# A change to a kernel

A Trainium2 kernel in raw Bass. Each change is traced through the code before it is run; then its result is given, and at the end why.

## The inputs

From the reference program:

~~~python
D_MODEL = 1024
BATCH = 1
SEQ = 1024
DEPTH = 2
GRID_W = 64
Q_BLOCK = 128
HEAD_DIM = 64
EPS = 1e-6
ROPE_THETA = 10000.0
A_HEADS = 8
A_KV_HEADS = 2
A_GROUPS = A_HEADS // A_KV_HEADS
A_Q = A_HEADS * HEAD_DIM
A_KV = A_KV_HEADS * HEAD_DIM
A_OUT = A_Q
B_HEADS = 8
B_NOPE = 64
B_ROPE = 32
B_V = 64
B_Q_LORA = 256
B_KV_LORA = 128
B_OUT = B_HEADS * B_V
C_HEADS = 16
C_KV_HEADS = 4
C_GROUPS = C_HEADS // C_KV_HEADS
C_Q = C_HEADS * HEAD_DIM
C_KV = C_KV_HEADS * HEAD_DIM
WINDOW = 128
EVEN_IN = A_Q + 2 * A_KV + A_OUT + B_Q_LORA + B_KV_LORA + B_ROPE + B_OUT
EVEN_MIX = A_OUT + B_OUT
ODD_IN = C_Q + 2 * C_KV + C_Q
ODD_MIX = C_Q
N_EVEN = (DEPTH + 1) // 2
N_ODD = DEPTH // 2
DEPTH_2 = 1
CHUNK = 64
D_MIX = D_MODEL
D_LRU = D_MIX // 2
LRU_BLOCKS = 8
LRU_BLOCK = D_LRU // LRU_BLOCKS
CONV_WIDTH = 4
LRU_C = 8.0
GLA_HEADS = 4
GLA_DV = (D_MIX - D_LRU) // GLA_HEADS
GLA_DK = GLA_DV // 2
GLA_K = GLA_HEADS * GLA_DK
GLA_V = GLA_HEADS * GLA_DV
GATE_RANK = 16
GATE_TAU = 16.0
def setup_inputs(seed=0):
    out = dict(first_inputs(seed))
    for name, value in second_inputs(seed + 1).items():
        if name != "x":
            out[name + "_2"] = value
    return out
def setup_inputs(seed=0):
    import zlib
    import numpy as np
    out = dict(_drawn_inputs(seed))
    spreads = {}
    factors = {'norm_w': 8.0,
     'a_q_norm': 8.0,
     'a_k_norm': 8.0,
     'b_q_lora_norm': 8.0,
     'b_kv_lora_norm': 8.0,
     'c_sink': 8.0,
     'norm1_2': 2.899,
     'lru_ba_2': 36.326,
     'lru_bi_2': 32.542,
     'gla_b_alpha_2': 8.0,
     'gla_norm_2': 6.818,
     'norm2_2': 4.29,
     'final_norm_2': 7.767,
     'conv_b_2': 3.217}
    for name, (base, spread) in spreads.items():
        noise = np.random.default_rng([zlib.crc32(name.encode()), seed]).standard_normal(out[name].shape)
        drawn = base * np.exp(spread * noise) if base else spread * noise
        out[name] = __import__('jax').numpy.asarray(drawn.astype(out[name].dtype))
    for name, factor in factors.items():
        out[name] = (out[name] * factor).astype(out[name].dtype)
    return out
~~~

## The kernel

This version passes the check below. Parts that the changes do not touch are left out, as marked.

~~~python
from contextlib import ExitStack
import numpy as np
import concourse.bass as bass
from concourse import mybir
F32 = mybir.dt.float32
F32R = mybir.dt.float32r
ALU = mybir.AluOpType
ACT = mybir.ActivationFunctionType
AX_X = mybir.AxisListType.X
P = 128
SEQ = 1024
DM = 1024
TT = SEQ // P
DT = DM // P
HALF = 512
HD = 64
# ... lines 17 to 19 left out
A_HEADS, A_KV = 8, 2
# ... lines 21 to 55 left out
    at = angles(tok, B_ROPE)
# ... lines 57 to 65 left out
    at, where = 0, {}
# ... lines 67 to 70 left out
class Signal:
    def __init__(self, sem, known):
        self.sem, self.known, self.n, self.values = sem, known, 0, {}
    def up(self, *key, by=1):
        self.n += by
        self.values[key] = self.n
        return self.sem, by
    def landed(self, *key):
        return self.up(*key, by=16)
    def at(self, *key):
        return self.sem, (1 if self.known is None else self.known[key])
    def all_so_far(self):
        return self.sem, self.n
    def steps(self, *names):
        return [Step(self, name) for name in names]
# ... lines 86 to 88 left out
    def up(self, *key):
        return self.chain.up(self.name, *key)
    def at(self, *key):
        return self.chain.at(self.name, *key)
def rows(i, n=P):
    return slice(i * n, (i + 1) * n)
def halves(h):
    return slice(h * HALF, (h + 1) * HALF)
def build(nc, d, where, known):
# ... lines 98 to 100 left out
    def signal(name):
        signals[name] = Signal(ctx.enter_context(nc.semaphore(name)), known[name] if known else None)
        return signals[name]
    BASE = 16512
    def place(name, kb, shape, dt=F32):
        return nc.alloc_sbuf_tensor_at(name, shape, dt, offset=BASE + int(kb * 1024))
# ... lines 107 to 109 left out
    ps = ctx.enter_context(nc.psum_tensor("ps", [P, 8, HALF], F32))
    def pair(b, r=slice(0, P)):
        return ps[r, b:b + 2, :].rearrange("p b n -> p (b n)")
# ... lines 113 to 123 left out
    NM, RS, RI, MX, ES = (place(n, 1.53125 + 0.03125 * i, [P, 4]) for i, n in enumerate(("NM", "RS", "RI", "MX", "ES")))
# ... lines 125 to 127 left out
    IDENT = place("IDENT", 2.0625, [P, P])
# ... lines 129 to 131 left out
    X = place("X", 3, [P, DT, SEQ])
    SQX = place("SQX", 35, [P, 3, SEQ])
    MIX = place("MIX", 79.5, [P, DT, SEQ])
# ... lines 135 to 187 left out
    def act_evict(t, dst, func=ACT.Copy, scale=1.0):
        act.wait_ge(*w_used.at(t))
        act.activation(dst, pair(2 * (t % 2), slice(0, tiles[t].m)), func, scale=scale).then_inc(*ev_act.up(t))
# ... lines 191 to 242 left out
    def pe_token_sums(n, bank, buffer=SQX, summed=sq_summed):
# ... lines 244 to 250 left out
    def dve_inverse_root(n, sums, out):
        dve.tensor_scalar(MS[:, :], sums, 1.0 / DM, EPS, ALU.mult, ALU.add).then_inc(*ms_made.up(n))
        dve.wait_ge(*sr_made.at(n))
        dve.reciprocal(out[:, :], SR[:, :]).then_inc(*rc_made.up(n))
    def dve_spread(n, rc):
        dve.wait_ge(*rc_made.at(n))
        dve.tensor_copy(SQX[:, 0, :].rearrange("p (t n) -> p t n", t=TT),
                        rc[:, :].unsqueeze(2).to_broadcast([P, TT, P])).then_inc(*spread_made.up(n))
    def pe_spread(n):
        pe.wait_ge(*spread_made.at(n))
        for t in range(TT):
            last = pe.transpose(pair(6)[:, rows(t)], SQX[:, 0, rows(t)], IDENT[:, :])
# ... lines 263 to 283 left out
    def act_split_mix(n):
        for f in range(DT):
            act.activation(HH[:, f, :], MIX[:, f, :], ACT.Copy).then_inc(*m_high.up(n, f))
    def dve_split_mix(n):
        for f in range(DT):
            dve.wait_ge(*m_high.at(n, f))
            dve.tensor_tensor(HL[:, f, :], MIX[:, f, :], HH[:, f, :].bitcast(F32), ALU.subtract).then_inc(*m_low.up(n, f))
# ... lines 291 to 372 left out
    def sp_start():
        sp.dma_start(IDENT[:, :], const("ident")).then_inc(*ident_in.landed())
# ... lines 375 to 380 left out
    def pe_start():
        pe.wait_ge(*ident_in.at())
        pe.wait_ge(*packs_in.at(len(packs) - 1))
        pe.transpose(ps[:, 0, 0:P], PACKA[:, :], IDENT[:, :])
        pe.transpose(ps[:, 0, P:2 * P], PACKB[:, :], IDENT[:, :]).then_inc(*packs_turned.up())
        pe.wait_ge(*x_in.at())
        for f in range(DT):
# ... lines 388 to 391 left out
            for t in range(TT):
                last = pe.transpose(pair(2 * (f % 2))[:, rows(t)], XIN[:, t, rows(f)], IDENT[:, :])
# ... lines 394 to 445 left out
    def act_even_gates():
        act_high(EVEN_GATES[0])
        act_normalize(0, MOD[:, 0:8])
        def evict(i, t):
            act_evict(t, MIX[:, i // 2 + 4 * (i % 2), :], ACT.Silu)
# ... lines 451 to 457 left out
    def dve_even_gates():
        dve_normalize(0, GS[:, 0, :], MOD[:, 0:8])
        dve.tensor_scalar(QKG[:, 0:4], col["a_q_norm"].to_broadcast([P, 4]), HD ** -0.5, None, ALU.mult)
# ... lines 461 to 477 left out
    rope_mm, rope_turned = signal("rope_pe").steps("mm", "turned")
    rope_copied, rope_sr = signal("rope_act").steps("copied", "sr")
    rope_ms, rope_rc, rope_spread, rope_parts, rope_added, rope_done = signal("rope_dve").steps(
        "ms", "rc", "spread", "parts", "added", "done")
    va_turned, va_copied, krs_high, krs_low = signal("va_turned"), signal("va_copied"), signal("krs_high"), signal("krs_low")
    lat_summed, lat_turned = signal("lat_pe").steps("summed", "turned")
    lat_copied, lat_sr, lat_high = signal("lat_act").steps("copied", "sr", "high")
    lat_ms, lat_rc, lat_spread, lat_scaled, lat_low = signal("lat_dve").steps("ms", "rc", "spread", "scaled", "low")
# ... lines 486 to 495 left out
    def act_rope_copy(t, r, gain, rows_=slice(0, P), square=True, G=None):
# ... lines 497 to 503 left out
    def pe_rope_swap(t, r, swap, rows_=slice(0, P), G=None):
# ... lines 505 to 513 left out
    def dve_rope_norm(r):
# ... lines 515 to 517 left out
        dve.reciprocal(rc, sr).then_inc(*rope_rc.up(r))
        dve.wait_ge(*rope_rc.at(r))
        dve.tensor_copy(RWD[:, :].rearrange("p (w n) -> p w n", n=HD),
                        rc.unsqueeze(2).to_broadcast([P, 2 * TT, HD])).then_inc(*rope_spread.up(r))
# ... lines 522 to 524 left out
    def dve_rope_add(r, dst, cos, sin, rows_=slice(0, P), G=None, T2=None):
# ... lines 526 to 530 left out
    def pe_even_proj():
        pe.wait_ge(*tables_in.at(6))
        for j, t in enumerate(EVEN_PROJ):
            pe_tile(t, HH, HL)
            if 2 <= j < 7:
                r = j - 2
                pe.wait_ge(*rope_spread.at(r))
                for n in range(TT):
                    last = pe.transpose(pair(4)[:, rows(n)], RWD[:, rows(n)], IDENT[:, :])
# ... lines 540 to 547 left out
            if j == 6:
                pe.wait_ge(*rope_parts.at(4, 0))
                pe_rope_swap(EVEN_KR, 5, SWAPB, slice(0, B_ROPE)).then_inc(*rope_mm.up(5))
                pe.wait_ge(*rope_done.at(4))
                pe.wait_ge(*ev_act.at(EVEN_V))
                for n in range(TT):
                    last = pe.transpose(pair(4)[:, rows(n)], VFA[:, rows(n)], IDENT[:, :])
# ... lines 555 to 558 left out
        for n in range(2):
            pe.wait_ge(*lat_spread.at(n))
            pe.wait_ge(*ev_act.at(EVEN_LAT[2]))
            for t in range(TT):
                last = pe.transpose(pair(2 * n)[:, rows(t)], WDL[:, n, rows(t)], IDENT[:, :])
# ... lines 564 to 572 left out
    def act_even_proj():
        act.wait_ge(*qk_gains.at())
        for j, t in enumerate(EVEN_PROJ):
            if t + 1 <= EVEN_LAT[-1]:
                act_high(t + 1)
            if 1 <= j < 6:
                act_rope_root(j - 1)
            if j < 5:
                if j == 0:
                    act.wait_ge(*mod_tiles.at(1, 5))
                    act.wait_ge(*mod_sum.at(1, 5))
                if j >= 2:
                    act.wait_ge(*rope_added.at(j - 2))
                act_rope_copy(t, j, QKG[:, j:j + 1])
            elif j == 5:
                act_evict(t, VFA[:, :])
            elif j == 6:
                act.wait_ge(*rope_added.at(3))
                act_rope_copy(t, 5, 1.0, slice(0, B_ROPE), square=False)
                act.wait_ge(*rope_added.at(5))
                act.activation(KRS[0:32, :], RWD[0:32, :], ACT.Copy).then_inc(*krs_high.up(0))
                act.activation(KRS[32:64, :], RWD[0:32, :], ACT.Copy).then_inc(*krs_high.up(1))
            else:
                c = j - 7
                act.wait_ge(*w_used.at(t))
                act.activation(LAT[:, c, :], pair(2 * (t % 2)), ACT.Copy).then_inc(*lat_copied.up(c))
                act.activation(SQ2[:, c, :], pair(2 * (t % 2)), ACT.Square).then_inc(*ev_act.up(t))
        for n in range(2):
            act.wait_ge(*lat_ms.at(n))
            act.activation(SML[:, n, 1, :], SML[:, n, 0, :], ACT.Sqrt).then_inc(*lat_sr.up(n))
        for j, hi in enumerate((CQH[:, 0, :], CQH[:, 1, :], CKH[:, 0, :])):
            act.wait_ge(*lat_scaled.at(j))
            act.activation(hi, LAT[:, j, :], ACT.Copy).then_inc(*lat_high.up(j))
    def pool_even_proj():
        for t in EVEN_PROJ:
            pool_low(t)
    def dve_even_proj():
        dve.wait_ge(*tables_in.at(6))
        for j in range(1, 7):
            if j >= 2:
                r = j - 2
                dve.wait_ge(*rope_turned.at(r))
                dve.wait_ge(*rope_added.at(r))
                dve.tensor_tensor(QKA[:, r, :], QKA[:, r, :], pair(4), ALU.mult).then_inc(*rope_done.up(r))
            if j < 6:
                r = j - 1
                dve.wait_ge(*rope_mm.at(r))
                dve_rope_norm(r)
                if r:
                    dve.wait_ge(*rope_added.at(r - 1))
                dve_rope_add(r, QKA[:, r, :], COSA, SINA)
        dve.wait_ge(*rope_mm.at(5))
        dve.wait_ge(*rope_added.at(4))
        dve_rope_add(5, RWD[0:B_ROPE, :], COSB, SINB, slice(0, B_ROPE))
        dve.wait_ge(*va_turned.at())
        dve.tensor_copy(VA[:, :, :].rearrange("p t n -> p (t n)"), pair(4)).then_inc(*va_copied.up())
        for i in range(2):
            dve.wait_ge(*krs_high.at(i))
            dve.tensor_tensor(KRS[64 + 32 * i:96 + 32 * i, :], RWD[0:32, :], KRS[0:32, :].bitcast(F32),
                              ALU.subtract).then_inc(*krs_low.up(i))
        dve.wait_ge(*lat_summed.at(1))
        dve.tensor_copy(S1[:, :], ps[:, 5, 0:TT]).then_inc(*lat_ms.up("second"))
        dve.wait_ge(*lat_ms.at("second"))
        dve.tensor_tensor(S1[:, :], ps[:, 4, 0:TT], S1[:, :], ALU.add).then_inc(*lat_ms.up("both"))
        dve.wait_ge(*lat_ms.at("both"))
        dve.tensor_scalar(SML[:, 0, 0, :], S1[:, :], 1.0 / B_QL, EPS, ALU.mult, ALU.add).then_inc(*lat_ms.up(0))
        dve.wait_ge(*lat_summed.at(2))
        dve.tensor_scalar(SML[:, 1, 0, :], ps[:, 6, 0:TT], 1.0 / B_KVL, EPS, ALU.mult, ALU.add).then_inc(*lat_ms.up(1))
        for n in range(2):
            dve.wait_ge(*lat_sr.at(n))
            dve.reciprocal(SML[:, n, 2, :], SML[:, n, 1, :]).then_inc(*lat_rc.up(n))
            dve.wait_ge(*lat_rc.at(n))
            dve.tensor_copy(WDL[:, n, :].rearrange("p (t n) -> p t n", t=TT),
                            SML[:, n, 2, :].unsqueeze(2).to_broadcast([P, TT, P])).then_inc(*lat_spread.up(n))
        for j, (hi, lo, gain) in enumerate(((CQH[:, 0, :], CQL[:, 0, :], col["q_lora"][:, 0:1]),
                                            (CQH[:, 1, :], CQL[:, 1, :], col["q_lora"][:, 1:2]),
                                            (CKH[:, 0, :], CKL[:, 0, :], col["kv_lora"][:, 0:1]))):
            dve.wait_ge(*lat_turned.at(j // 2))
            dve.wait_ge(*lat_copied.at(j))
            dve.scalar_tensor_tensor(LAT[:, j, :], LAT[:, j, :], gain, pair(2 * (j // 2)), ALU.mult,
                                     ALU.mult).then_inc(*lat_scaled.up(j))
            dve.wait_ge(*lat_high.at(j))
# ... lines 655 to 665 stand in the diff
    def pool_in_turn():
        pool.wait_ge(*pool_made.all_so_far())
    N = A_HEADS * TT
    class Dense:
        pass
    A = Dense()
    A.QD1, A.QD2 = place("A_QD1", 3, [P, 2, SEQ], F32R), place("A_QD2", 11, [P, 2, SEQ], F32R)
    A.VS = place("A_VS", 19, [P, 2, TT, P], F32R)
    A.KS = place("A_KS", 27, [P, 2, SEQ], F32R)
    A.OT, A.O2 = place("A_OT", 35, [P, 2, 2 * P]), place("A_O2", 37, [P, 2, 2 * P])
# ... lines 676 to 681 stand in the diff
    A.passes = lambda h: ((A.QD1[:, h % 2, :], A.KS[:, h // 4, :]), (A.QD2[:, h % 2, :], A.KS[:, h // 4, :]))
    A.v_of = lambda h: h // 4
    A.v_first = lambda h: h % 4 == 0
    A.values = lambda h: VA[:, :, rows(h // 4, HD)]
    B = Dense()
    QN, KN, QR = place("QN", 143.5, [P, 4, SEQ]), place("KN", 159.5, [P, 4, SEQ]), place("QR", 175.5, [P, 2, SEQ])
    VB = place("VB", 47, [P, TT, B_HEADS * HD])
    B.QD1, B.QD2 = place("B_QD1", 3, [P, 2, SEQ], F32R), place("B_QD2", 11, [P, 2, SEQ], F32R)
    B.VS = place("B_VS", 19, [P, 2, TT, P], F32R)
    B.KS, B.QRS = place("B_KS", 27, [P, 2, SEQ], F32R), place("B_QRS", 35, [P, 2, SEQ], F32R)
    B.OT, B.O2 = place("B_OT", 43, [P, 2, 2 * P]), place("B_O2", 45, [P, 2, 2 * P])
# ... lines 693 to 698 stand in the diff
    B.passes = lambda h: ((B.QD1[:, h % 2, :], B.KS[:, h % 2, :]), (B.QD2[:, h % 2, :], B.KS[:, h % 2, :]),
                          (B.QRS[:, h % 2, :], KRS[:, :]))
    B.v_of = lambda h: h % 2
    B.v_first = lambda h: True
    B.values = lambda h: VB[:, :, rows(h, HD)]
    def rope_parts_of(h):
        a = 32 * (h % 4)
        return a, (a + 64) % P, (a + 32) % P, (a + 96) % P
    def act_query(D, h, piece):
        g, base = D.tag, (h % 2) * HD
        if piece < 2:
            if h >= 2 and piece == 0:
                act.wait_ge(*s_done.at(g, 8 * (h - 2) + 7))
            act.activation(D.QD1[rows(piece, HD), h % 2, :], D.q(h), ACT.Copy).then_inc(*q_high.up(g, h, piece))
        elif piece == 2:
            act.activation(D.KS[base:base + HD, h % 2, :], KN[base:base + HD, h // 2, :], ACT.Copy).then_inc(*k_high.up(g, h))
        else:
            src, at = QR[rows(h % 4, 32), h // 4, :], rope_parts_of(h)[piece - 3]
            act.activation(D.QRS[at:at + 32, h % 2, :], src, ACT.Copy).then_inc(*r_high.up(g, h, piece - 3))
    def rest_query(eng, D, h, piece):
        g, base = D.tag, (h % 2) * HD
        q_low, k_low, r_low = lows(h)
        if piece < 2:
            eng.wait_ge(*q_high.at(g, h, 1))
            eng.tensor_tensor(D.QD2[rows(piece, HD), h % 2, :], D.q(h), D.QD1[base:base + HD, h % 2, :].bitcast(F32),
                              ALU.subtract).then_inc(*q_low.up(g, h, piece))
        elif piece == 2:
            eng.wait_ge(*k_high.at(g, h))
            eng.tensor_tensor(D.KS[HD - base:2 * HD - base, h % 2, :], KN[base:base + HD, h // 2, :],
                              D.KS[base:base + HD, h % 2, :].bitcast(F32), ALU.subtract).then_inc(*k_low.up(g, h))
        else:
            src, parts = QR[rows(h % 4, 32), h // 4, :], rope_parts_of(h)
            at = parts[piece - 1]
            eng.wait_ge(*r_high.at(g, h, 1))
            eng.tensor_tensor(D.QRS[at:at + 32, h % 2, :], src, D.QRS[parts[0]:parts[0] + 32, h % 2, :].bitcast(F32),
                              ALU.subtract).then_inc(*r_low.up(g, h, piece - 3))
    def pool_values(D, h):
        g, v = D.tag, D.VS[:, D.v_of(h), :, :]
        if g == "B" and h >= 2:
            pool.wait_ge(*pv_done.at(g, 4 * (h - 2) + 3))
        if h:
            pool_in_turn()
        pool.tensor_copy(v[:, :, 0:HD], D.values(h)).then_inc(*v_high.up(g, h))
        pool.wait_ge(*v_high.at(g, h))
        pool.tensor_tensor(v[:, :, HD:P], D.values(h), v[:, :, 0:HD].bitcast(F32), ALU.subtract).then_inc(*v_low.up(g, h))
    def pe_dense(D):
        g = D.tag
        for s in range(N + 4):
            if s < N:
                h, q, b = s // 8, s % 8, 2 * (s % 2)
                if q == 0:
                    q_low, k_low, r_low = lows(h)
                    pe.wait_ge(*q_low.at(g, h, 1))
                    if g == "B":
                        pe.wait_ge(*k_low.at(g, h))
                        pe.wait_ge(*r_low.at(g, h, 1))
                if s >= 2:
                    pe.wait_ge(*e_done.at(g, s - 2))
                passes = D.passes(h)
                for n, (qs, ks) in enumerate(passes):
                    for j in range(2):
                        last = pe.matmul(ps[:, b + j, :], qs[:, rows(q)], ks[:, halves(j)], start=(n == 0),
                                         stop=(n == len(passes) - 1))
# ... lines 762 to 768 stand in the diff
                    for k in range(4):
                        last = pe.transpose(ps[:, 4 + j, rows(k)], D.PR[:, p % 3, rows(4 * j + k)], IDENT[:, :])
                    last.then_inc(*t_done.up(g, p, j))
            if s >= 4:
                p = s - 3 - s % 2
                pg, h = p // 2, p // 8
                if s % 2 == 0:
                    pe.wait_ge(*l_out.at(g, p, 1))
                    if p % 8 == 1 and D.v_first(h):
                        pe.wait_ge(*v_low.at(g, h))
                    if pg >= 2:
                        pe.wait_ge(*o2_done.at(g, pg - 2))
                for k in range(4 * (s % 2), 4 * (s % 2) + 4):
                    for n, pt in enumerate((D.PTH, D.PTL)):
# ... lines 783 to 805 stand in the diff
                    dve.wait_ge(*pv_done.at(g, p // 2 - 2))
                for j in range(2):
                    dve.wait_ge(*h_out.at(g, p, j))
# ... lines 809 to 817 stand in the diff
                dve.tensor_tensor(D.O2[o, pg % 2, :], ps[0:HD, 6 + pg % 2, 0:2 * P], D.OT[o, pg % 2, :],
                                  ALU.add).then_inc(*o2_done.up(g, pg))
    def act_dense(D):
        g = D.tag
        for piece in (0, 1) if g == "A" else (0, 1, 2, 3, 4):
            act_query(D, 0, piece)
        for s in range(N + 6):
            c = slice(s % 4, s % 4 + 1)
            if 2 <= s < N + 2:
                p = s - 2
                if p >= 4 and p % 2 == 0:
                    act.wait_ge(*pv_done.at(g, p // 2 - 2))
                for j in range(2):
                    act.wait_ge(*t_done.at(g, p, j))
                    act.activation(D.PTH[p // 2 % 2][:, 4 * j:4 * j + 4, rows(p % 2)],
# ... lines 833 to 838 stand in the diff
                pg = (s - 5) // 2
                act.wait_ge(*pv_done.at(g, pg))
                if pg >= 2:
                    act.wait_ge(*o2_done.at(g, pg - 2))
                act.activation(D.OT[rows(pg // 4 % 2, HD), pg % 2, :], ps[HD:P, 6 + pg % 2, 0:2 * P],
                               ACT.Copy).then_inc(*ot_done.up(g, pg))
            h = s // 8 + 1
            if h < 8:
                for piece in {1: (0, 1), 3: (2,), 4: (3, 4)}.get(s % 8, ()):
                    if piece < 2 or g == "B":
                        act_query(D, h, piece)
    def pool_dense(D):
# ... lines 851 to 861 stand in the diff
            h = s // 8 + 1
            if h < 8:
                for piece in {1: (0,), 2: (1,), 3: (2,), 4: (3,), 5: (4,)}.get(s % 8, ()):
                    if piece < 2 or g == "B":
                        pool_in_turn()
                        rest_query(pool, D, h, piece)
                if s % 8 == 5 and D.v_first(h):
                    pool_values(D, h)
    def act_a_keys():
        for g in range(A_KV):
            act.wait_ge(*lat_low.at(2))
            act.activation(A.KS[rows(g, HD), g, :], QKA[rows(g, HD), 4, :], ACT.Copy).then_inc(*k_high.up("A", g))
    def dve_a_keys():
        for g in range(A_KV):
            dve.wait_ge(*k_high.at("A", g))
            dve.tensor_tensor(A.KS[rows(1 - g, HD), g, :], QKA[rows(g, HD), 4, :], A.KS[rows(g, HD), g, :].bitcast(F32),
                              ALU.subtract).then_inc(*first_lows[1].up("A", g))
    def act_attention_a():
        act.wait_ge(*lat_low.at(2))
        act_a_keys()
        act_dense(A)
    def dve_attention_a():
        dve_a_keys()
        dve_dense(A)
    def pe_attention_a():
        pe.wait_ge(*lat_scaled.at(2))
        pe.wait_ge(*first_lows[1].at("A", 1))
        pe_dense(A)
    def pool_attention_a():
        pool.wait_ge(*lat_low.at(2))
        pool.wait_ge(*va_copied.at())
        pool_dense(A)
    UV, UVH, UVL = (place("UV", 15, [P, B_HEADS * HD]), place("UVH", 17, [P, B_HEADS * HD], F32R),
                    place("UVL", 19, [P, B_HEADS * HD], F32R))
    BG, BT2 = place("BG", 3, [P, 2, SEQ]), place("BT2", 11, [P, SEQ])
    uv_in, uv_high, uv_low, vb_done, vb_copied = (signal("uv_in"), signal("uv_high"), signal("uv_low"), signal("vb_done"),
                                                  signal("vb_copied"))
    B_PROJ = B_NOPES + B_ROPES + B_KEYS
    B_SCALE = (B_NOPE + B_ROPE) ** -0.5
    def sp_b_proj():
        for t in B_PROJ[:2]:
            sp_weights(t)
        sp.wait_ge(*s_done.at("A", N - 1))
        sp.dma_start(UV[:, :], d["b_w_uv"][0].rearrange("c h e -> c (h e)")).then_inc(*uv_in.landed())
        for t in B_PROJ[2:]:
            sp_weights(t)
    def pe_b_proj():
        pe.wait_ge(*e_done.at("A", N - 1))
        for i, t in enumerate(B_PROJ):
            high, low = (CQH, CQL) if i < 6 else (CKH, CKL)
            pe_tile(t, high, low)
            if 5 <= i < 7:
                r = i - 5
                if r == 0:
                    pe.wait_ge(*o2_done.at("A", N // 2 - 1))
                else:
                    pe.wait_ge(*rope_parts.at("B0", 0))
                pe_rope_swap(B_ROPES[r], r, SWAPB, G=BG).then_inc(*rope_mm.up(f"B{r}"))
        pe.wait_ge(*uv_low.at())
        pe.wait_ge(*ev_act.at(B_KEYS[3]))
        for t in range(TT):
            if t >= 4:
                pe.wait_ge(*vb_copied.at(t - 4))
            for n, (c, w) in enumerate(((CKH, UVH), (CKL, UVH), (CKH, UVL))):
                last = pe.matmul(ps[:, t % 4, :], c[:, 0, rows(t)], w[:, :], start=(n == 0), stop=(n == 2))
            last.then_inc(*vb_done.up(t))
    def act_b_proj():
        act_high(B_PROJ[0])
        for i, t in enumerate(B_PROJ):
            if i + 1 < len(B_PROJ):
                act_high(t + 1)
            if i < 4:
                act_evict(t, QN[:, i, :], scale=B_SCALE)
            elif i < 6:
                act_rope_copy(t, i - 4, B_SCALE, square=False, G=BG)
            else:
                act_evict(t, KN[:, i - 6, :])
        act.wait_ge(*uv_in.at())
        act.activation(UVH[:, :], UV[:, :], ACT.Copy).then_inc(*uv_high.up())
        for t in range(TT):
            act.wait_ge(*vb_done.at(t))
            act.activation(VB[:, t, :], ps[:, t % 4, :], ACT.Copy).then_inc(*vb_copied.up(t))
    def pool_b_proj():
        pool_in_turn()
        for t in B_PROJ:
            pool_low(t)
    def dve_b_proj():
        for r in range(2):
            g, dst = BG[:, r % 2, :], QR[:, r, :]
            dve.wait_ge(*rope_mm.at(f"B{r}"))
            if r:
                dve.wait_ge(*rope_added.at("B0"))
            dve.tensor_tensor(BT2[:, :], pair(6), SINB[:, :], ALU.mult).then_inc(*rope_parts.up(f"B{r}", 0))
            dve.tensor_tensor(g, g, COSB[:, :], ALU.mult).then_inc(*rope_parts.up(f"B{r}", 1))
            dve.wait_ge(*rope_parts.at(f"B{r}", 1))
            dve.tensor_tensor(dst, BT2[:, :], g, ALU.add).then_inc(*rope_added.up(f"B{r}"))
        dve.wait_ge(*uv_high.at())
        dve.tensor_tensor(UVL[:, :], UV[:, :], UVH[:, :].bitcast(F32), ALU.subtract).then_inc(*uv_low.up())
    def act_attention_b():
        act.wait_ge(*uv_low.at())
        act_dense(B)
    def dve_attention_b():
        dve_dense(B)
    def pe_attention_b():
        pe.wait_ge(*vb_copied.at(TT - 1))
        pe_dense(B)
    def pool_attention_b():
        pool.wait_ge(*vb_copied.at(TT - 1))
        pool_dense(B)
    def sp_even_out():
        sp.wait_ge(*mixed.at("B", N // 2 - 1))
# ... lines 973 to 976 left out
    def pe_even_out():
        pe.wait_ge(*e_done.at("B", N - 1))
# ... lines 979 to 982 left out
    def act_even_out():
        act.wait_ge(*mixed.at("B", N // 2 - 1))
# ... lines 985 to 988 left out
    def pool_even_out():
        pool_in_turn()
        for t in EVEN_OUT:
            pool_low(t)
    def dve_even_out():
        dve.wait_ge(*mixed.at("B", N // 2 - 1))
# ... lines 995 to 1013 left out
    def pe_odd_proj():
        for i, t in enumerate(ODD_PROJ):
            pe_tile(t, HH, HL, made=(lambda k: n_low.at(1, k)) if i == 0 else None)
        for f in range(2):
            pe.wait_ge(*ev_act.at(ODD_KV[2 + f]))
            for t in range(TT):
                last = pe.transpose(pair(4 + 2 * f)[:, rows(t)], VFC[:, f, rows(t)], IDENT[:, :])
            last.then_inc(*vc_turned.up(f))
    def act_odd_proj():
        act_high(ODD_PROJ[0])
        act_normalize(1, MOD[:, 24:32])
        def evict(i, t):
            if i < 8:
                act_evict(t, MIX[:, i, :], ACT.Silu)
# ... lines 1028 to 1045 left out
    C_PR = place("C_PR", 167.5, [P, 3, WIN])
# ... lines 1047 to 1053 left out
    def b_low_of(h):
        return (bias_low if h else first_b_low).at(h)
# ... lines 1056 to 1059 left out
    def sp_attention_c():
# ... lines 1061 to 1063 left out
        sp.dma_start(SINK[:, :], d["c_sink"][0:1, :].to_broadcast([P, C_HEADS])).then_inc(*c_tables.landed(2))
# ... lines 1065 to 1072 left out
    def rest_c_bias(eng, h):
        eng.wait_ge(*b_high.at(h))
        eng.tensor_tensor(BL[:, h % 2, :], BF[:, :], BH[:, h % 2, :].bitcast(F32), ALU.subtract).then_inc(
            *(bias_low if h else first_b_low).up(h))
# ... lines 1077 to 1079 left out
    def rest_c_query(eng, h, piece):
        base, q_low = (h % 2) * HD, lows(h)[0]
        eng.wait_ge(*q_high.at("C", h, 1))
        eng.tensor_tensor(C_QD2[rows(piece, HD), h % 2, :], QC[rows(h % 2, HD), h // 2, :],
                          C_QD1[base:base + HD, h % 2, :].bitcast(F32), ALU.subtract).then_inc(*q_low.up("C", h, piece))
    def pool_c_values(h):
        i = h // 4
        v = C_VS[:, i % 2, :, :]
        if i >= 2:
            pool.wait_ge(*pv_done.at("C", 32 * (i - 1) - 1))
        if h:
            pool_in_turn()
        pool.tensor_copy(v[:, :, 0:HD], VC[:, :, rows(i, HD)]).then_inc(*v_high.up("C", h))
        pool.wait_ge(*v_high.at("C", h))
        pool.tensor_tensor(v[:, :, HD:P], VC[:, :, rows(i, HD)], v[:, :, 0:HD].bitcast(F32),
                           ALU.subtract).then_inc(*v_low.up("C", h))
    def pe_attention_c():
# ... lines 1097 to 1099 left out
        for s in range(NC + 3):
            if s < NC:
# ... lines 1102 to 1107 left out
                if s >= 3:
                    pe.wait_ge(*e_done.at("C", s - 3))
                sc, k = ps[:, s % 3, 0:w], slice(lo * P, hi * P)
# ... lines 1111 to 1114 left out
            if 2 <= s < NC + 2:
                p = s - 2
                lo, hi, _ = window(p % 8)
                pe.wait_ge(*p_scaled.at("C", p))
                if p >= 3:
                    pe.wait_ge(*l_out.at("C", p - 3))
                for k in range(hi - lo):
                    last = pe.transpose(ps[:, 3 + p % 3, rows(k)], C_PR[:, p % 3, rows(k)], IDENT[:, :])
                last.then_inc(*t_done.up("C", p))
            if s >= 3:
# ... lines 1125 to 1128 left out
                if p % 32 == 0:
                    pe.wait_ge(*v_low.at("C", h))
# ... lines 1131 to 1136 left out
                last.then_inc(*pv_done.up("C", p))
    def dve_attention_c():
# ... lines 1139 to 1147 left out
        for s in range(NC + 5):
            c, pc = slice(s % 4, s % 4 + 1), slice((s - 1) % 4, (s - 1) % 4 + 1)
            if s < NC:
                lo, hi, _ = window(s % 8)
                dve.wait_ge(*s_done.at("C", s))
                dve.tensor_reduce(MX[:, c], ps[:, s % 3, 0:(hi - lo) * P], AX_X, ALU.max).then_inc(*mx_done.up(s))
            if 1 <= s <= NC:
                dve.wait_ge(*f_done.at(s - 1))
                dve.tensor_tensor(RS[:, pc], RS[:, pc], ES[:, pc], ALU.add).then_inc(*total.up(s - 1))
            if s < NC:
                dve.wait_ge(*mx_done.at(s))
                dve.tensor_scalar(NM[:, c], MX[:, c], SINK[:, s // 8:s // 8 + 1], -1.0, ALU.max,
                                  ALU.mult).then_inc(*m_done.up("C", s))
            if 1 <= s <= NC:
                lo, hi, _ = window((s - 1) % 8)
                pr = C_PR[:, (s - 1) % 3, 0:(hi - lo) * P]
                dve.wait_ge(*total.at(s - 1))
                dve.reciprocal(RI[:, pc], RS[:, pc]).then_inc(*ri_done.up("C", s - 1))
                dve.wait_ge(*ri_done.at("C", s - 1))
                dve.tensor_scalar(pr, pr, RI[:, pc], None, ALU.mult).then_inc(*p_scaled.up("C", s - 1))
            if 2 <= s < NC + 2:
                p = s - 2
                lo, hi, _ = window(p % 8)
                if p >= 3:
                    dve.wait_ge(*pv_done.at("C", p - 3))
# ... lines 1173 to 1176 left out
            if s >= 6 and s % 2 == 0:
# ... lines 1178 to 1180 left out
                if g >= 2:
                    dve.wait_ge(*mixed.at("C", g - 2))
                dve.tensor_tensor(C_O2[o, g % 2, :], ps[0:HD, 6 + g % 2, 0:2 * P], C_OT[o, g % 2, :],
                                  ALU.add).then_inc(*o2_done.up("C", g))
    def act_attention_c():
# ... lines 1186 to 1190 left out
        act.activation(IDR[:, :], IDENT[:, :], ACT.Copy).then_inc(*idr_made.up())
# ... lines 1192 to 1194 left out
        for s in range(NC + 5):
            c = slice(s % 4, s % 4 + 1)
            if 2 <= s < NC + 2:
                p = s - 2
                lo, hi, _ = window(p % 8)
                act.wait_ge(*t_done.at("C", p))
                if p >= 3:
                    act.wait_ge(*pv_done.at("C", p - 3))
# ... lines 1203 to 1205 left out
            if s < NC:
                lo, hi, _ = window(s % 8)
                w = (hi - lo) * P
                act.wait_ge(*m_done.at("C", s))
                act.activation(C_PR[:, s % 3, 0:w], ps[:, s % 3, 0:w], ACT.Exp, bias=NM[:, c],
                               accum_out=RS[:, c]).then_inc(*e_done.up("C", s))
                act.activation(ES[:, c], SINK[:, s // 8:s // 8 + 1], ACT.Exp, bias=NM[:, c]).then_inc(*f_done.up(s))
            if s >= 5 and s % 2 == 1 and s - 4 < NC:
                g = (s - 4) // 2
                act.wait_ge(*pv_done.at("C", s - 4))
# ... lines 1216 to 1225 left out
    def pool_attention_c():
        pool.wait_ge(*vc_copied.at(1))
        pool_c_values(0)
        for s in range(NC + 5):
            if s >= 6 and s % 2 == 0:
# ... lines 1231 to 1233 left out
                mix = MIX[o, h // 2, rows(g % 4, 2 * P)]
                pool.wait_ge(*o2_done.at("C", g))
                pool_in_turn()
                pool.tensor_tensor(mix, C_O2[o, g % 2, :], mix, ALU.mult).then_inc(*mixed.up("C", g))
            h = s // 8 + 1
            if h < C_HEADS:
                if s % 8 == 1:
                    pool_in_turn()
                    rest_c_bias(pool, h)
                elif s % 8 in (3, 4):
                    pool_in_turn()
# ... lines 1245 to 1251 left out
    def sp_odd_out():
        sp_weights(ODD_OUT[0])
        sp.wait_ge(*mixed.at("C", NC // 2 - 1))
# ... lines 1255 to 1257 left out
    def pe_odd_out():
        pe.wait_ge(*e_done.at("C", NC - 1))
# ... lines 1260 to 1267 left out
    def act_odd_out():
        act.wait_ge(*mixed.at("C", NC // 2 - 1))
# ... lines 1270 to 1276 left out
    def pool_odd_out():
        pool_in_turn()
        for t in ODD_OUT:
            pool_low(t)
    def dve_odd_out():
        dve.wait_ge(*mixed.at("C", NC // 2 - 1))
# ... lines 1283 to 1318 left out
    def act_second_proj():
# ... lines 1320 to 1324 left out
        def evict(i, t):
            if i < 8:
                act_evict(t, MIX[:, i // 2 + 4 * (i % 2), :], (ACT.Gelu_apprx_tanh, ACT.Silu)[i % 2])
# ... lines 1328 to 1339 left out
    def dve_second_proj():
# ... lines 1341 to 1348 left out
        dve.reciprocal(SP8[:, 3, :], SP8[:, 2, :]).then_inc(*soft.up("over"))
# ... lines 1350 to 1378 left out
    lru_r, lru_i, lru_e, lru_th, lru_rt = signal("lru_act").steps("r", "i", "e", "th", "rt")
    lru_conv, lru_ix, lru_sq, lru_x, lru_h, lru_mixed = signal("lru_dve").steps("conv", "ix", "sq", "x", "h", "mixed")
    gla_mm, kd_turned, v_turned, state_mm = signal("gla_pe").steps("mm", "kd_turned", "v_turned", "state_mm")
    gla_z, gla_abs, gla_exp, gla_ln, gla_dec, gla_decay, v_copied = signal("gla_act").steps(
        "z", "abs", "exp", "ln", "dec", "decay", "v_copied")
    gla_lg, gla_bc, gla_left, gla_kd, kd_copied, state = signal("gla_dve").steps(
        "lg", "bc", "left", "kd", "kd_copied", "state")
    o_mm, o_sums, o_turned = signal("o_pe").steps("mm", "sums", "turned")
    o_sq, o_sr = signal("o_act").steps("sq", "sr")
    o_gated, o_ms, o_rc, o_spread, o_done = signal("o_dve").steps("gated", "ms", "rc", "spread", "done")
# ... lines 1389 to 1442 left out
    def dve_recurrent():
        w = col["conv_w"]
        for t in range(4):
# ... lines 1446 to 1474 left out
            dve.tensor_tensor(MIX[:, t, :], E2[:, :], MIX[:, t, :], ALU.mult).then_inc(*lru_mixed.up(t))
            yield
    def pe_states():
        for f in range(2):
# ... lines 1479 to 1486 left out
            for t in range(TT):
                last = pe.transpose(pair(6)[:, rows(t)], T3[:, rows(t)], IDENT[:, :])
# ... lines 1489 to 1491 left out
        for f in range(4):
            if f >= 2:
                pe.wait_ge(*v_copied.at(f - 2))
            for t in range(TT):
                last = pe.transpose(pair(4 + 2 * (f % 2))[:, rows(t)], VG[:, f, rows(t)], IDENT[:, :])
# ... lines 1497 to 1507 left out
    def act_states():
        for f in range(2):
# ... lines 1510 to 1528 left out
            act.activation(DEC[:, f, :].unsqueeze(2), end, ACT.Exp, scale=1.0 / GATE_TAU).then_inc(*gla_dec.up(f))
# ... lines 1530 to 1542 left out
    def dve_states():
        for f in range(2):
# ... lines 1545 to 1554 left out
            dve.tensor_tensor(T3[:, :].rearrange("p (c t) -> p c t", t=CHUNK),
                              chunks[:, :, CHUNK - 1:CHUNK].to_broadcast([P, NCH, CHUNK]), chunks,
# ... lines 1557 to 1582 left out
    def pe_outputs(second):
        heads, po, SQ, _, _ = outputs_of(second)
        for i, hd in enumerate(heads):
# ... lines 1586 to 1604 left out
            for t in range(TT):
                last = pe.transpose(pair(po + 2)[:, rows(t)], SQ[:, rows(t)], IDENT[:, :])
# ... lines 1607 to 1624 left out
    def dve_outputs(second):
        heads, po, SQ, OB, small = outputs_of(second)
        for i, hd in enumerate(heads):
# ... lines 1628 to 1631 left out
            dve.scalar_tensor_tensor(OB[:, :], pair(po), col["gla_norm"], MIX[:, 4 + hd, :], ALU.mult,
# ... lines 1633 to 1640 left out
            dve.reciprocal(small[:, 2, :], small[:, 1, :]).then_inc(*o_rc.up(hd))
            dve.wait_ge(*o_rc.at(hd))
            dve.tensor_copy(SQ[:, :].rearrange("p (t n) -> p t n", t=TT),
                            small[:, 2, :].unsqueeze(2).to_broadcast([P, TT, P])).then_inc(*o_spread.up(hd))
# ... lines 1645 to 1648 left out
            dve.tensor_tensor(MIX[:, 4 + hd, :], OB[:, :], pair(po + 2), ALU.mult).then_inc(*o_done.up(hd))
# ... lines 1650 to 1805 left out
    def sp_end():
        sp.dma_start(GAIN[:, :], d["final_norm_2"].rearrange("(o n) -> o n", o=1).to_broadcast([P, DM])).then_inc(
# ... lines 1808 to 1814 left out
    def pe_end_turn(t):
        if t >= 3:
            pe.wait_ge(*out_scaled.at(t - 3))
        for f in range(DT):
            last = pe.transpose(pair(PAIRS[t % 3])[:, rows(f)], X[:, f, rows(t)], IDENT[:, :])
# ... lines 1820 to 1949 left out
~~~

## The check

Each version is built for the chip and then run in the instruction-level simulator with its race detector on. The run must end, and the outputs must be finite and agree with the reference within bounds. A version can fail by a data race, a semaphore race, a deadlock, NaN or inf, wrong values, a read of memory that it has not written, or a refusal by the build. The simulator fills memory that was never written with NaN and refuses most reads of bytes that still belong to an earlier tile.

## Change 1, to the kernel above

~~~diff
--- before.py
+++ after.py
@@ -655,11 +655,13 @@
             dve.tensor_tensor(lo, LAT[:, j, :], hi.bitcast(F32), ALU.subtract).then_inc(*lat_low.up(j))
     s_done, m_done, e_done, ri_done, p_scaled = (signal("s_done"), signal("m_done"), signal("e_done"), signal("ri_done"),
                                                  signal("p_scaled"))
+    gated = signal("gated")
     t_done, h_out, l_out, pv_done, ot_done, o2_done = (signal("t_done"), signal("h_out"), signal("l_out"),
                                                        signal("pv_done"), signal("ot_done"), signal("o2_done"))
     q_high, k_high, r_high = signal("q_high"), signal("k_high"), signal("r_high")
     pool_made = signal("pool_made")
-    mixed, v_high, v_low, bias_low, *pool_lows = pool_made.steps("mixed", "v_high", "v_low", "bias_low", "q_low", "k_low", "r_low")
+    mixed, ri_wide, v_high, v_low, bias_low, *pool_lows = pool_made.steps("mixed", "ri_wide", "v_high", "v_low", "bias_low",
+                                                                          "q_low", "k_low", "r_low")
     first_lows = signal("first_low").steps("q_low", "k_low", "r_low")
     def lows(h):
         return pool_lows if h else first_lows
@@ -676,6 +678,7 @@
     A.PR = place("A_PR", 143.5, [P, 3, SEQ])
     A.PTH = [place("A_PTH0", 155.5, [P, TT, 2 * P], F32R), place("A_PTH1", 163.5, [P, TT, 2 * P], F32R)]
     A.PTL = [place("A_PTL0", 171.5, [P, TT, 2 * P], F32R), place("A_PTL1", 39, [P, TT, 2 * P], F32R)]
+    A.RID = place("A_RID", 179.5, [P, 2, HD])
     A.tag = "A"
     A.q = lambda h: QKA[rows(h % 2, HD), h // 2, :]
     A.mix = lambda h: h // 2
@@ -693,6 +696,7 @@
     B.PR = place("B_PR", 183.5, [P, 3, SEQ])
     B.PTH = [place("B_PTH0", 119.5, [P, TT, 2 * P], F32R), place("B_PTH1", 127.5, [P, TT, 2 * P], F32R)]
     B.PTL = [place("B_PTL0", 135.5, [P, TT, 2 * P], F32R), place("B_PTL1", 195.5, [P, TT, 2 * P], F32R)]
+    B.RID = place("B_RID", 203.5, [P, 2, HD])
     B.tag = "B"
     B.q = lambda h: QN[rows(h % 2, HD), h // 2, :]
     B.mix = lambda h: 4 + h // 2
@@ -762,7 +766,7 @@
                 last.then_inc(*s_done.up(g, s))
             if 2 <= s < N + 2:
                 p = s - 2
-                pe.wait_ge(*p_scaled.at(g, p))
+                pe.wait_ge(*e_done.at(g, p))
                 for j in range(2):
                     if p >= 1:
                         pe.wait_ge(*l_out.at(g, p - 1, j))
@@ -783,23 +787,19 @@
                         last = pe.matmul(ps[:, 6 + pg % 2, 0:2 * P], D.VS[:, D.v_of(h), k, :], pt[pg % 2][:, k, :],
                                          start=(k == 0 and n == 0), stop=(k == TT - 1 and n == 1))
                 if s % 2 == 1:
+                    pe.wait_ge(*ri_wide.at(g, pg))
+                    for k in range(2):
+                        last = pe.transpose(ps[0:HD, 6 + pg % 2, rows(2 + k)], D.RID[:, k, :], IDENT[:, :])
                     last.then_inc(*pv_done.up(g, pg))
     def dve_dense(D):
         g = D.tag
         for piece in (0, 1) if g == "A" else (0, 1, 2, 3, 4):
             rest_query(dve, D, 0, piece)
         for s in range(N + 6):
-            c, pc = slice(s % 4, s % 4 + 1), slice((s - 1) % 4, (s - 1) % 4 + 1)
-            if 1 <= s <= N:
-                dve.wait_ge(*e_done.at(g, s - 1))
-                dve.reciprocal(RI[:, pc], RS[:, pc]).then_inc(*ri_done.up(g, s - 1))
             if s < N:
                 dve.wait_ge(*s_done.at(g, s))
-                dve.tensor_reduce(NM[:, c], pair(2 * (s % 2)), AX_X, ALU.max, negate=True).then_inc(*m_done.up(g, s))
-            if 1 <= s <= N:
-                pr = D.PR[:, (s - 1) % 3, :]
-                dve.wait_ge(*ri_done.at(g, s - 1))
-                dve.tensor_scalar(pr, pr, RI[:, pc], None, ALU.mult).then_inc(*p_scaled.up(g, s - 1))
+                dve.tensor_reduce(NM[:, s % 4:s % 4 + 1], pair(2 * (s % 2)), AX_X, ALU.max, negate=True).then_inc(
+                    *m_done.up(g, s))
             if 2 <= s < N + 2:
                 p = s - 2
                 if p >= 4 and p % 2 == 0:
@@ -809,9 +809,20 @@
                     at = (slice(0, P), slice(4 * j, 4 * j + 4), rows(p % 2))
                     dve.tensor_tensor(D.PTL[p // 2 % 2][at], ps[:, 4 + j, :].rearrange("p (k n) -> p k n", k=4),
                                       D.PTH[p // 2 % 2][at].bitcast(F32), ALU.subtract).then_inc(*l_out.up(g, p, j))
+            if 3 <= s < N + 2 and s % 2 == 1:
+                pg = (s - 3) // 2
+                c = slice(2 * (pg % 2), 2 * (pg % 2) + 2)
+                dve.wait_ge(*e_done.at(g, 2 * pg + 1))
+                if pg >= 2:
+                    dve.wait_ge(*ri_wide.at(g, pg - 2))
+                dve.reciprocal(RI[:, c], RS[:, c]).then_inc(*ri_done.up(g, pg))
             if s >= 7 and s % 2 == 1:
                 pg = (s - 6) // 2
-                o = rows(pg // 4 % 2, HD)
+                h = pg // 4
+                o = rows(h % 2, HD)
+                mix = MIX[o, D.mix(h), rows(pg % 4, 2 * P)]
+                dve.wait_ge(*pv_done.at(g, pg))
+                dve.tensor_tensor(mix, ps[0:HD, 6 + pg % 2, 2 * P:4 * P], mix, ALU.mult).then_inc(*gated.up(g, pg))
                 dve.wait_ge(*ot_done.at(g, pg))
                 if pg >= 2:
                     dve.wait_ge(*mixed.at(g, pg - 2))
@@ -833,6 +844,8 @@
                                    ps[:, 4 + j, :].rearrange("p (k n) -> p k n", k=4), ACT.Copy).then_inc(*h_out.up(g, p, j))
             if s < N:
                 act.wait_ge(*m_done.at(g, s))
+                if s >= 3:
+                    act.wait_ge(*t_done.at(g, s - 3, 1))
                 act.activation(D.PR[:, s % 3, :], pair(2 * (s % 2)), ACT.Exp, bias=NM[:, c],
                                accum_out=RS[:, c]).then_inc(*e_done.up(g, s))
             if s >= 6 and s % 2 == 0:
@@ -851,11 +864,20 @@
         g = D.tag
         pool_values(D, 0)
         for s in range(N + 6):
+            if 3 <= s < N + 2 and s % 2 == 1:
+                pg = (s - 3) // 2
+                pool.wait_ge(*ri_done.at(g, pg))
+                if pg:
+                    pool.wait_ge(*pv_done.at(g, pg - 1))
+                pool_in_turn()
+                pool.tensor_copy(D.RID[:, :, :], RI[:, 2 * (pg % 2):2 * (pg % 2) + 2].unsqueeze(2).to_broadcast(
+                    [P, 2, HD])).then_inc(*ri_wide.up(g, pg))
             if s >= 7 and s % 2 == 1:
                 pg = (s - 6) // 2
                 h = pg // 4
                 o = rows(h % 2, HD)
                 mix = MIX[o, D.mix(h), rows(pg % 4, 2 * P)]
+                pool.wait_ge(*gated.at(g, pg))
                 pool.wait_ge(*o2_done.at(g, pg))
                 pool_in_turn()
                 pool.tensor_tensor(mix, D.O2[o, pg % 2, :], mix, ALU.mult).then_inc(*mixed.up(g, pg))
~~~

### Trace

1. The hunks in order.
   - A semaphore `gated` is added, and a step `ri_wide` on the `pool_made` chain.
   - `A.RID` [P,2,64] fp32 goes at 179.5 KB and `B.RID` at 203.5 KB.
   - The PE transposes wait on `e_done(p)` instead of `p_scaled(p)`.
   - PE gains a `ri_wide` wait and two transposes into `ps[0:64, 6+pg%2, 256:512]` before `pv_done`.
   - DVE loses the per-s reciprocal and the PR scaling. It gains one reciprocal per group (`RS` to `RI`) and a `gated` multiply of MIX by PSUM.
   - ACT gains a wait on `t_done(s-3,1)`.
   - Pool gains the RID broadcast and a `gated` wait.

2. Algebra. PR now holds exp(s-max), and the PV result is a sum over keys for each query column. The divisor is per query.
   - `RID[:, k, :]` is [128 queries, 64], each row constant. Its transpose is [64,128], 1/sum along columns.
   - `rows(2 + k)` gives 256:384 and 384:512, and `gated` reads `2 * P:4 * P`. For pg=0, k=0 is s=0 and k=1 is s=1, the query order of `rows(pg % 4, 2 * P)`.
   - MIX becomes gate times 1/sum, and Pool multiplies it by O2. O2 is the high and low value halves added, so both get the factor once. The values agree.

3. RS and RI columns. ACT writes `RS[:, s%4]`.
   - For pg=0, s=0,1 fill columns 0,1, with c=0:2. For pg=1, s=2,3 fill columns 2,3, with c=2:4. pg=31 uses s=62,63, again columns 2,3.
   - The reciprocal waits `e_done(2pg+1)`, so both columns are there.
   - Can ACT overwrite column 0 at s=4 before reciprocal(0)? ACT waits `m_done(4)`, issued by DVE at s=4, after the s=3 reciprocal on the same FIFO queue. It cannot.

4. Removed waits: DVE used to wait `e_done(s-1)` each trip. Does NM still survive? NM column 0 is rewritten at s=4 after `s_done(4)`. PE issued scores 4 only after `e_done(2)`, which follows exp(0), the reader. This closes. Score banks are still held by `e_done(s-2)`, and each exp follows its `m_done`, hence the max read.

5. Removed `p_scaled`: PR slot s%3. At s=3 exp writes slot 0, read by the PE transposes of p=0. The new `act.wait_ge(*t_done.at(g, s - 3, 1))` covers j=1, and j=0 is earlier on PE, where matmuls complete in order. For the forward direction, PE reads PR after `e_done(g, p)`, whose increment rides on the exp itself.

6. RI reuse. reciprocal(2) at s=7 rewrites columns 0:2, and `ri_wide(0)` is awaited. Pool's read of RI(0) is finished. RID has one buffer: Pool waits `pv_done(pg-1)`, whose increment is now on the last RID transpose of pg-1. Both new reuse hazards have their own wait.

7. PSUM banks 6 and 7. At s=4, PE runs k=0..3 of pg=0 into bank 6; at s=5 it runs k=4..7 with stop, then the transposes.
   - Might a transpose clear bits of a running group? The group has ended, and the PSUM page of the Trainium skill says `first_mm` clears bits and not data. Columns 0:256 stay readable.
   - Next use of bank 6 is pg=2 at s=8, after `o2_done(0)`. DVE issued gated(0) before o2(0), so its PSUM read is over too.

8. Bank collision. ACT copies `ps[HD:P, 6, 0:256]` after `pv_done(0)`, while DVE's gated(0) reads `ps[0:HD, 6, 256:512]` after the same wait. In the last two groups, where DVE no longer waits on `h_out`, such a pair can now overlap in one bank. Partitions 64-127 against 0-63 are different quadrants, which that PSUM page says can be accessed together. o2(0) reads the same lower half on the same engine. PE is on bank 7 for pg=1, and returns to bank 6 only after `o2_done(0)`.

9. Deadlock, first trips.
   - DVE s=3: m_done(3), l_out(1), reciprocal(0) after e_done(1). Pool s=3: ri_wide(0). PE s=5: PV(0), transposes, pv_done(0).
   - Pool s=5: ri_done(1), pv_done(0), ri_wide(1), then the query and value pieces of h=1, which PE needs from s=8.
   - PE s=7: ri_wide(1), pv_done(1).
   - Pool s=7: ri_done(2) from DVE s=7, pv_done(1), ri_wide(2), then gated(0) and o2_done(0). DVE s=7 gives those after pv_done(0) and ot_done(0), the latter from ACT s=6.
   - PE s=8 waits o2_done(0), present. DVE s=11 waits mixed(0), from Pool s=7.

   No wait points forward.

10. A middle trip and the tail. At s=37, pg=17 for Pool: pv_done(16) comes from PE s=37, which needs ri_wide(16) from Pool s=35. For B values, h=5 at Pool s=37 waits pv_done(15), from PE s=35. At the end, s=65 < 66 gives pg=31 for the reciprocal and RID. PE s=67 has p=63, pg=31. DVE and Pool s=69 give pg=31 for gated and mixed. 32 of each, no orphan wait.

11. Semaphore order. `ri_wide` shares `pool_made`, and `pool_in_turn()` stands before its copy, so increments stay serial despite the independent Q7 cores. `gated` is raised by DVE alone. Later `mixed.at` values come from `known`, by key, so the longer chain shifts them consistently.

12. Operand legality. Pool touches only SBUF: RI (broadcast) and RID. `gated` has one PSUM input and one SBUF input, the latter starting where the output does, and writes fp32 to SBUF. The transpose takes [128,64] fp32 with the 128 identity into 64 partitions from 0. The MIX multiply is elementwise in place, and Pool waits on `gated` before touching the slice.

13. Placement. `A.PTL[0]` is 8*256*4 = 8192 bytes, 171.5 to 179.5; A.RID takes 179.5 to 180.
   - QR row 1 begins at 179.5 but is written only after `rope_mm("B1")`, issued by PE after every RID(A) transpose.
   - `B.PTL[1]` ends at 203.5 and B.RID takes 203.5 to 204, below the 207.875 KB that 224 KiB less BASE leaves.
   - Whatever else lives at 179.5 in phase A and at 203.5 in phase B is placed in left-out lines. Printed placements show no overlap with anything live. This is the only thing not closed on the lines given.

14. Phase borders. The first RID write in A follows `lat_low(2)` and e_done(1), after the projection work. In B, B.RID follows `vb_copied(7)`. RI for B is rewritten after pv_done("A",31) by way of PE, and so after Pool's last read. In B's first trips `pg >= 2` is false, and this chain covers them.

15. Weighing. No fault is met on the printed lines. The riskiest new access is DVE's gated read of bank 6+pg%2 beside ACT's OT copy and PE's reuse, closed by disjoint quadrants and by `pe.wait_ge(*o2_done.at(g, pg - 2))`. The remaining doubt is the RID bytes in unseen placements. The forecast is a pass.

Verdict before the run: it passes the check (chance of passing: 86 in 100).

### Result

The version passed the check. It also gave the right result on a Trainium2 chip.

## Why change 1 passed

A near version failed with a data race:

~~~text
PsumBankConflict: PSUM bank conflict (core 0): Activation READ(ps) and the earlier DVE READ(ps) both use PSUM bank 6, partitions 64-95, and nothing orders them: the earlier instruction is DVE instruction #499 and engine Activation is only synchronized with DVE instructions through #493.
Prior Instruction I-19358 : DVE TensorTensor wait:S[pv_done]>=31 out=[dt.float32@MIX_77_set+527872:[[8192, 64], [1, 256]]] in=[dt.float32@ps_set+265472:[[4096, 64], [1, 256]], dt.float32@MIX_77_set+527872:[[8192, 64], [1, 256]]] op=AluOpType.mult  update:S[gated]++1
[cut]
~~~

From that version to this one:

~~~diff
--- before.py
+++ after.py
@@ -679,5 +679,5 @@
     A.PTH = [place("A_PTH0", 155.5, [P, TT, 2 * P], F32R), place("A_PTH1", 163.5, [P, TT, 2 * P], F32R)]
     A.PTL = [place("A_PTL0", 171.5, [P, TT, 2 * P], F32R), place("A_PTL1", 39, [P, TT, 2 * P], F32R)]
-    A.RID = place("A_RID", 179.5, [P, 2, P])
+    A.RID = place("A_RID", 179.5, [P, 2, HD])
     A.tag = "A"
     A.q = lambda h: QKA[rows(h % 2, HD), h // 2, :]
@@ -697,5 +697,5 @@
     B.PTH = [place("B_PTH0", 119.5, [P, TT, 2 * P], F32R), place("B_PTH1", 127.5, [P, TT, 2 * P], F32R)]
     B.PTL = [place("B_PTL0", 135.5, [P, TT, 2 * P], F32R), place("B_PTL1", 195.5, [P, TT, 2 * P], F32R)]
-    B.RID = place("B_RID", 203.5, [P, 2, P])
+    B.RID = place("B_RID", 203.5, [P, 2, HD])
     B.tag = "B"
     B.q = lambda h: QN[rows(h % 2, HD), h // 2, :]
@@ -790,5 +790,5 @@
                     pe.wait_ge(*ri_wide.at(g, pg))
                     for k in range(2):
-                        last = pe.transpose(ps[:, 6 + pg % 2, rows(2 + k)], D.RID[:, k, :], IDENT[:, :])
+                        last = pe.transpose(ps[0:HD, 6 + pg % 2, rows(2 + k)], D.RID[:, k, :], IDENT[:, :])
                     last.then_inc(*pv_done.up(g, pg))
     def dve_dense(D):
@@ -823,5 +823,5 @@
                 mix = MIX[o, D.mix(h), rows(pg % 4, 2 * P)]
                 dve.wait_ge(*pv_done.at(g, pg))
-                dve.tensor_tensor(mix, ps[o, 6 + pg % 2, 2 * P:4 * P], mix, ALU.mult).then_inc(*gated.up(g, pg))
+                dve.tensor_tensor(mix, ps[0:HD, 6 + pg % 2, 2 * P:4 * P], mix, ALU.mult).then_inc(*gated.up(g, pg))
                 dve.wait_ge(*ot_done.at(g, pg))
                 if pg >= 2:
@@ -872,5 +872,5 @@
                 pool_in_turn()
                 pool.tensor_copy(D.RID[:, :, :], RI[:, 2 * (pg % 2):2 * (pg % 2) + 2].unsqueeze(2).to_broadcast(
-                    [P, 2, P])).then_inc(*ri_wide.up(g, pg))
+                    [P, 2, HD])).then_inc(*ri_wide.up(g, pg))
             if s >= 7 and s % 2 == 1:
                 pg = (s - 6) // 2
~~~

The tightest place is PSUM bank 6 or 7 after `pv_done`. In the last two groups of each phase it frees two reads that nothing orders against each other: ACT's OT copy of `ps[HD:P, 6 + pg % 2, 0:2 * P]`, and DVE's new multiply, which there waits only on `pv_done` and runs before its `ot_done` wait. Their columns are disjoint, but that gives no safety. By the PSUM page of the Trainium skill, two engines may not use one bank and 32-partition quadrant together, reads included, while different quadrants may be used at once.

The line that keeps it right is `ps[0:HD, 6 + pg % 2, 2 * P:4 * P]`. It holds the gating read to partitions 0 to 63 for every head, while ACT stays on 64 to 127. Only the output and the MIX operand move to the upper half.

The near version read `ps[o, ...]`. For odd heads `o` is 64 to 127. The message shows exactly that: a DVE TensorTensor after pv_done>=31, which is pg 30 of A, head 7, bank 6, partitions 64-95, with an Activation read not ordered after it. The Activation instruction is cut off; likely it is the OT copy. The changed transpose writes only `ps[0:HD, ...]`, enough for the read that remains. The near version on a chip: not run. The page measures such read pairs as collisions with error 1004 and wrong data.

The trace in hindsight. The forecast was right. Step 8 decided it: it found the pair of reads and closed it by quadrants, the rule the near version broke. Step 9 is false in one place: at Pool s=5, "then the query and value pieces of h=1, which PE needs from s=8". In A the query pieces of h=1 come at s=1 and s=2, and no values are made, since `A.v_first` holds only for h 0 and 4. In B, s=5 gives query piece 4 and the values, and PE waits for those values at s=12. The deadlock conclusion stands. Step 13 rested on left-out placements; the pass removes that doubt for the simulated run, and the chip gave the right result.

To carry over. When a change adds a second engine's read to a PSUM bank already being evacuated, compare bank and 32-partition quadrant for both parities of the head index, not columns, unless a semaphore orders the two reads.
